# A change to a kernel

A Trainium2 kernel in raw Bass for eight cores. Each change is traced through the code before it is run; then its result is given, and at the end why.

## The inputs

From the reference program:

~~~python
D_MODEL = 1024
BATCH = 1
SEQ = 512
DEPTH = 1
N_MEM = 256
EPS = 1e-6
D_RNN = D_MODEL
LRU_BLOCKS = 8
LRU_BLOCK = D_RNN // LRU_BLOCKS
LRU_C = 8.0
CONV_W = 4
FOX_HEADS = 8
FOX_HEAD_DIM = D_MODEL // FOX_HEADS
D_FOX = FOX_HEADS * FOX_HEAD_DIM
Q_BLOCK = 128
MEM_HEADS = 4
MEM_HEAD_DIM = D_MODEL // MEM_HEADS
D_MEMATT = MEM_HEADS * MEM_HEAD_DIM
N_BRANCH = 3
D_FF = 4 * D_MODEL
OFF_LRU = 0
OFF_Q = OFF_LRU + D_RNN
OFF_K = OFF_Q + D_FOX
OFF_V = OFF_K + D_FOX
OFF_MQ = OFF_V + D_FOX
OFF_GATE = OFF_MQ + D_MEMATT
OFF_F = OFF_GATE + N_BRANCH * D_MODEL
N_IN = OFF_F + FOX_HEADS
kernel_name = 'hybrid_rglru_fox_memory_block'
_drawn_inputs = setup_inputs
def setup_inputs(seed: int = 0) -> dict:
    key = jax.random.key(seed)
    ks = jax.random.split(key, 26)
    f32 = jnp.float32
    def nrm(k, shape, fan_in):
        return jax.random.normal(k, shape, f32) * (fan_in ** -0.5)
    def gain(k):
        return 1.0 + 0.02 * jax.random.normal(k, (DEPTH, D_MODEL), f32)
    def small(k, shape):
        return 0.01 * jax.random.normal(k, shape, f32)
    a_c = jax.random.uniform(ks[8], (DEPTH, D_RNN), f32, minval=0.9, maxval=0.999)
    a0 = a_c ** (1.0 / LRU_C)
    lru_lambda = jnp.log(a0) - jnp.log1p(-a0)
    return {
        'x': jax.random.normal(ks[0], (BATCH, SEQ, D_MODEL), f32),
        'mem': jax.random.normal(ks[1], (BATCH, N_MEM, D_MODEL), f32),
        'g_mix_pre': gain(ks[2]),
        'w_in': nrm(ks[3], (DEPTH, D_MODEL, N_IN), D_MODEL),
        'conv_w': nrm(ks[4], (DEPTH, CONV_W, D_RNN), CONV_W),
        'conv_b': small(ks[5], (DEPTH, D_RNN)),
        'w_r': nrm(ks[6], (DEPTH, LRU_BLOCKS, LRU_BLOCK, LRU_BLOCK), LRU_BLOCK),
        'b_r': small(ks[7], (DEPTH, LRU_BLOCKS, LRU_BLOCK)),
        'w_i': nrm(ks[9], (DEPTH, LRU_BLOCKS, LRU_BLOCK, LRU_BLOCK), LRU_BLOCK),
        'b_i': small(ks[10], (DEPTH, LRU_BLOCKS, LRU_BLOCK)),
        'lru_lambda': lru_lambda,
        'b_f': jax.random.uniform(ks[11], (DEPTH, FOX_HEADS), f32, minval=1.0, maxval=6.0),
        'g_mem': gain(ks[12]),
        'w_mem_kv': nrm(ks[13], (DEPTH, D_MODEL, 2 * D_MEMATT), D_MODEL),
        'b_gate': small(ks[14], (DEPTH, N_BRANCH, D_MODEL)),
        'w_pa': nrm(ks[15], (DEPTH, D_RNN, D_MODEL), D_RNN),
        'w_pb': nrm(ks[16], (DEPTH, D_FOX, D_MODEL), D_FOX),
        'w_pc': nrm(ks[17], (DEPTH, D_MEMATT, D_MODEL), D_MEMATT),
        'w_o': nrm(ks[18], (DEPTH, D_MODEL, D_MODEL), D_MODEL),
        'g_mix_post': gain(ks[19]),
        'g_mlp_pre': gain(ks[20]),
        'w_up': nrm(ks[21], (DEPTH, D_MODEL, D_FF), D_MODEL),
        'w_down': nrm(ks[22], (DEPTH, D_FF, D_MODEL), D_FF),
        'g_mlp_post': gain(ks[23]),
    }
def setup_inputs(seed=0):
    import zlib
    import numpy as np
    out = dict(_drawn_inputs(seed))
    spreads = {}
    factors = {'g_mix_pre': 3.254,
     'b_r': 64.0,
     'b_i': 64.0,
     'g_mem': 8.0,
     'b_gate': 24.585,
     'g_mix_post': 10.343,
     'g_mlp_pre': 43.203,
     'g_mlp_post': 61.891,
     'conv_b': 8.0}
    for name, (base, spread) in spreads.items():
        noise = np.random.default_rng([zlib.crc32(name.encode()), seed]).standard_normal(out[name].shape)
        drawn = base * np.exp(spread * noise) if base else spread * noise
        out[name] = __import__('jax').numpy.asarray(drawn.astype(out[name].dtype))
    for name, factor in factors.items():
        out[name] = (out[name] * factor).astype(out[name].dtype)
    return out
~~~

## The kernel

This version passes the check below. Parts that the changes do not touch are left out, as marked.

~~~python
# ... lines 1 to 3 stand in the diff
import concourse.mybir as mybir
F32 = mybir.dt.float32
F32R = mybir.dt.float32r
ALU = mybir.AluOpType
ACT = mybir.ActivationFunctionType
AX = mybir.AxisListType
NCORES = 8
P = 128
T = 512
OWN = T // NCORES
NT = T // P
D = 1024
KD = D // P
HALF = D // 2
NM = 256
MT = NM // P
HEADS = 8
MEM_HEADS = 4
CONV_W = 4
# ... lines 23 to 26 left out
OFF_F = 8 * D
FOX_SCALE = float(D // HEADS) ** -0.5
MEM_SCALE = float(D // MEM_HEADS) ** -0.5
MASKED = -1e30
LOG1P_TERMS = (1 / 15, 1 / 13, 1 / 11, 1 / 9, 1 / 7, 1 / 5, 1 / 3)
def four(name):
    return [(name, i) for i in range(4)]
UPS, DOWNS = ("up0", "up1", "up2", "up3"), ("dn0", "dn1", "dn2", "dn3")
BESIDE = four("q")[2:] + four("mq") + four("gc") + four("ga")
BESIDE_LRU = [BESIDE[b:b + 1] if b < 2 else BESIDE[2 * b - 2:2 * b] for b in range(KD)]
# ... lines 37 to 50 stand in the diff
    buffer, since = {}, {}
    for n in numbers:
        buffer[n] = min(free_at, key=lambda b: (free_at[b], b))
        since[n] = free_at[buffer[n]]
        free_at[buffer[n]] = n
    return buffer, since
BUFFER, SINCE = assign(STREAMED, {b: LATE_BUFFERS.get(b, FREE_AT_FIRST) for b in range(18)})
# ... lines 58 to 60 left out
LOAD_ORDER = sorted((n for n in range(len(SLOTS)) if n not in LRU_SLOTS[LRU_RAWS:]), key=lambda n: (SINCE[n], n))
RAW_BUFS = 1 + max(BUFFER.values())
USES = {n: sum(BUFFER[m] == BUFFER[n] for m in BUFFER if m < n) + 1 for n in BUFFER}
GEMMS = ("q", "mq", "gc", "ga", "gb", "pa", "pc", "pb", "wo")
BANK = {g: n % 2 for n, g in enumerate(GEMMS)}
GATES, BRANCHES = ("gc", "ga", "gb"), ("pa", "pc", "pb")
NATS = ("q", "mq", "yc")
NAT_BANK = (2, 3, 7)
WMK_BANK = (4, 5, 6, 7)
WMV_BANK = 4
WK_BANK = (2, 3, 1)
S_BANK = (4, 5, 6, 7)
# ... lines 73 to 75 left out
HID_BANK = (4, 5, 4, 5)
DN_BANK = 1
SUM_BANK, SQUARE_BANK = 6, 7
FILL_BANK = 1
# ... lines 80 to 88 stand in the diff
    STEPS += [("forget", 0)] if _b == 0 else [("lru_gates", _b - 1)]
    STEPS += BESIDE_LRU[_b][:1]
    STEPS += [("soft", 0)] if _b == 0 else []
    STEPS += [("roots", n) for n, batch in enumerate(SCAN_BATCHES) if batch[-1] == _b - 1]
    STEPS += BESIDE_LRU[_b][1:]
# ... lines 94 to 107 stand in the diff
STEPS += four("pb")[1:] + [("branch", "pb")] + four("wo")
STEPS += [("post", 0), ("row_sum", 0), ("row_sum", 1), ("turn_u2", 0)] + four("up0")
for _c, _next in enumerate(("up1", "up2", "dn0", "dn1")):
    if _c == 3:
        STEPS += four("up3")
    STEPS += [("relu", _c)] + four(_next)[:1] + [("hidden", _c)] + four(_next)[1:]
STEPS += four("dn2") + four("dn3") + [("norm_out", 0), ("row_sum", 2)]
GAIN_BANK = 6
TURN_BANK = (4, 2, 6, 4, 2, 2)
# ... lines 117 to 122 stand in the diff
    def __call__(self, ins):
        self.n += 1
        ins.then_inc(self.sem, 1)
        self.eng.wait_ge(self.sem, self.n)
def build_program():
    nc = bass.Bass("TRN2", target_bir_lowering=False)
    dram = lambda name, shape: nc.dram_tensor(name, shape, F32, kind="ExternalInput").ap()
    x_win = dram("x_win", [NT, P, D])
    x_own_in = dram("x_own", [P, HALF])
    mem_rows = dram("mem", [MT, P, D])
# ... lines 133 to 145 stand in the diff
    with ctx:
        KB = 1024
        base = -(-nc.sbuf_base // 32) * 32
        ctx.enter_context(nc.sbuf_tensor("arena", [P, 206 * 256], F32))
        def at(name, kib, shape, dt=F32):
            return nc.alloc_sbuf_tensor_at(name, [P] + shape, dt, offset=base + int(kib * KB))
        def sem(name):
            return ctx.enter_context(nc.semaphore(name))
        RAW, LRU_W, LRU_HI, UT, U, F, PR, XC, XCT, RR, GATE, OWNST, YA, YC, YB, QT, MQT, NAT, MERGED, CONST = (
            0, 64, 72, 80, 112, 128, 160, 168, 170, 174, 176, 182, 184, 186, 188, 190, 192, 194, 198, 200)
        SLOT_AT = [RAW + 8 * b for b in range(8)] + [LRU_W, LRU_HI, U, U + 8, PR, F, F + 8, UT + 24, F + 16, F + 24]
        raw = [at(f"raw{b}", kib, [2 * D]) for b, kib in enumerate(SLOT_AT)]
        LRU_AT = (LRU_W, LRU_W + 4, YC)
        lru_raw = [at(f"lru_raw{b}", kib, [D]) for b, kib in enumerate(LRU_AT)]
        lru_lo = [at(f"lru_lo{b}", kib, [D], F32R) for b, kib in enumerate(LRU_AT)]
        lru_hi = [at(f"lru_hi{b}", LRU_HI + 4 * b, [D], F32R) for b in range(2)]
        uT = at("uT", UT, [2, KD, T], F32R)
        u = at("u", U, [NT, D])
# ... lines 164 to 178 stand in the diff
        mqT = at("mqT", MQT, [KD, OWN])
        qT = at("qT", QT, [KD, OWN])
        wri_raw = at("wri_raw", PR, [KD, 2, P])
        xc = [at(f"xc{n}", kib, [T]) for n, kib in enumerate((XC, XCT + 2))]
        lru_r = at("lru_r", RR, [T])
        RING_AT = [F + 6 * s for s in range(LRU_RING)]
        lru_t = [at(f"lru_t{s}", kib, [T]) for s, kib in enumerate(RING_AT)]
        lru_x = [at(f"lru_x{s}", kib + 2, [T]) for s, kib in enumerate(RING_AT)]
        lru_a = [at(f"lru_a{s}", kib + 4, [T]) for s, kib in enumerate(RING_AT)]
        tri = at("tri", PR, [T])
        head_of = at("head_of", XCT + 2, [T])
        head_of_r = at("head_of_r", XCT + 2, [T], F32R)
        valid_row = at("valid_row", RR, [T])
        c_hi = at("c_hi", XCT, [T], F32R)
        c_lo = at("c_lo", RR, [T], F32R)
        f_row = at("f_row", XCT, [T])
        fox_q = at("fox_q", F, [2, KD, T], F32R)
        fox_p = at("fox_p", PR, [4, T])
        fox_pT = at("fox_pT", F, [2, NT, T], F32R)
        fox_mixed = at("fox_mixed", F + 16, [KD, T])
        gate = at("gate", GATE, [3, HALF])
        ya = at("ya", YA, [KD, OWN])
        yb = at("yb", YB, [KD, OWN])
        yc = at("yc", YC, [KD, OWN])
        prod = nat[1]
        merged = at("merged", MERGED, [HALF])
        x_own = at("x_own_sb", XC, [HALF])
        g_post = at("g_post", OWNST, [HALF])
        g_pre2 = at("g_pre2", MQT, [HALF])
        g_post2 = at("g_post2", YA, [HALF])
        h1 = at("h1", UT, [HALF])
        u2 = at("u2", UT + 2, [HALF])
        branch = at("branch", UT + 4, [HALF])
        u2T = at("u2T", UT + 6, [KD, OWN])
        mg = at("mg", UT + 8, [KD, OWN])
        hidden = at("hidden", UT + 12, [4, KD, OWN])
        relu = nat
# ... lines 216 to 229 stand in the diff
        eps = stat[:, 0, 15:16]
        rows = at("rows", CONST + 4.625, [4, 8])
        ps = ctx.enter_context(nc.psum_tensor("ps", [P, 8, HALF], F32))
        landed = [sem(f"landed{b}") for b in range(RAW_BUFS)]
# ... lines 234 to 237 left out
        g_mix_landed, g_mix_spread, g_mix_ready, g_mem_landed, params_landed, bias_landed = (
            sem("g_mix_landed"), sem("g_mix_spread"), sem("g_mix_ready"), sem("g_mem_landed"), sem("params_landed"), sem("bias_landed"))
        consts_ready, eps_ready = sem("consts_ready"), sem("eps_ready")
# ... lines 241 to 243 left out
        nat_ready, nat_turned, nat_used = sem("nat_ready"), sem("nat_turned"), sem("nat_used")
# ... lines 245 to 247 left out
        mem_q_hi, mem_q_lo = sem("mem_q_hi"), sem("mem_q_lo")
# ... lines 249 to 255 left out
        scan_t, scan_a, scan_xa, scan_root, scan_in, scanned, ya_ready = (
            sem("scan_t"), sem("scan_a"), sem("scan_xa"), sem("scan_root"), sem("scan_in"), sem("scanned"), sem("ya_ready"))
# ... lines 258 to 281 left out
        def heads_view(bank):
            return ps[:, bank].rearrange("p (k n) -> p k n", n=OWN)
# ... lines 284 to 292 left out
        def _(sp):
            def load(n):
# ... lines 295 to 311 left out
                elif b in (16, 17) and USES[n] == 1:
                    sp.wait_ge(*used("wv", 3))
# ... lines 314 to 328 left out
            sp.dma_start(y_out, branch[:]).then_inc(stored, 16)
            sp.wait_ge(stored, 16)
        @block.gpsimd
# ... lines 332 to 338 stand in the diff
                            pattern=[[-1, P]], channel_multiplier=1).then_inc(consts_ready, 1)
            q = slice(0, OWN)
            link(G.memset(pair[:], 0.0))
            for h in range(2):
                half = pair[:, h * OWN:(h + 1) * OWN]
                for b in (0, -OWN):
                    link(G.affine_select(out=half, in_=half, compare_op=ALU.not_equal, fill=1.0, base=b,
                                         pattern=[[-1, OWN]], channel_multiplier=1))
            link(G.memset(causal[q], 0.0))
            G.affine_select(out=causal[q], in_=causal[q], compare_op=ALU.is_ge, fill=MASKED, base=0,
                            pattern=[[-1, OWN]], channel_multiplier=1).then_inc(consts_ready, 1)
            def spread(dst, row, landed_sem):
                for h in range(2):
                    half = row[:, h * HALF:(h + 1) * HALF]
                    pool.dma_start(dst[h * OWN:(h + 1) * OWN], half.partition_broadcast(OWN)[:, 0]).then_inc(landed_sem, 16)
            for name, i in STEPS:
                if (name, i) == ("lru", 0):
                    pool.wait_ge(xc_begun, 1)
                    pool.dma_start(g_mem_all[:], gains["g_mem"].partition_broadcast(P)[:, 0]).then_inc(g_mem_landed, 16)
                    for g in GATES:
                        b = "abc".index(g[1])
                        spread(gate[:, GATES.index(g)], b_gate_in[b:b + 1], bias_landed)
                elif name == "roots":
                    for b in SCAN_BATCHES[i]:
# ... lines 363 to 365 left out
                        G.tensor_tensor(lru_x[s][:], lru_x[s][:], lru_t[s][:], ALU.mult).then_inc(scan_in, 1)
                elif name == "mem_scores":
# ... lines 368 to 370 left out
                    pool.dma_start(valid_row[0:HEADS], valid_row_in).then_inc(valid_landed, 16)
# ... lines 372 to 377 left out
                    G.affine_select(out=head_of[0:HEADS], in_=head_of[0:HEADS], compare_op=ALU.is_ge, fill=0.0,
                                    base=OWN - 1, pattern=[[-1, T]], channel_multiplier=OWN).then_inc(fox_consts, 1)
                elif name == "u_hl" and i == NT - 1:
                    pool.wait_ge(fs_done, 4)
                    link(G.tensor_copy(u_hl[:, 0, i], u[:, i]))
                    G.tensor_tensor(u_hl[:, 1, i], u[:, i], u_hl[:, 0, i].bitcast(F32), ALU.subtract).then_inc(u_hl_lo_pool, 1)
                elif (name, i) == ("gate", "gb"):
                    pool.wait_ge(*used("gb", 3))
# ... lines 386 to 389 left out
        def _(act):
            A = nc.scalar.activation
            link = Link(act, act_link)
            def split(b):
# ... lines 394 to 396 left out
                A(lru_hi[b % 2][:], lru_raw[b % LRU_RAWS][:], ACT.Copy).then_inc(lru_w_hi, 1)
            def norm(n):
                src = u[:, X_TILE[n]] if n < NT else mem_in[:, n - NT]
# ... lines 400 to 402 left out
                if n == NT:
                    act.wait_ge(nat_turned, 1)
                A(squares[:] if n < NT else ps[:, 2:4].rearrange("p b n -> p (b n)"), src, ACT.Square, accum_out=stat[:, 0, n:n + 1]).then_inc(norm_sum, 1)
# ... lines 406 to 408 left out
                A(stat[:, 2, n:n + 1], stat[:, 0, n:n + 1], ACT.Sqrt, scale=1.0 / D, bias=eps).then_inc(norm_std, 1)
            def high(n):
                bank = TURN_BANK[n]
                src = ps[:, bank:bank + 2].rearrange("p b (k n) -> p (b k) n", n=P)
# ... lines 413 to 417 left out
                dst = uT[:, 0, :, X_TILE[n] * P:(X_TILE[n] + 1) * P] if n < NT else memT[:, 0, :, (n - NT) * P:(n - NT + 1) * P]
                A(dst, src, ACT.Copy).then_inc(turned_hi, 1)
            def row_norm(n, src, ready, value):
                act.wait_ge(ready, value)
# ... lines 422 to 432 stand in the diff
                    norm(i)
                elif name == "gain":
                    act.wait_ge(g_mix_spread, 1)
                    A(g_mix_all[:], ps[:, GAIN_BANK:GAIN_BANK + 2].rearrange("p b n -> p (b n)"), ACT.Copy).then_inc(g_mix_ready, 1)
                elif name == "split":
                    split(i)
                elif name == "high_low":
                    high(i)
                elif name == "nat" and i != "yc":
                    n = NATS.index(i)
                    act.wait_ge(*used(i, 3))
                    A(nat[n % 2][:], ps[:, BANK[i]], ACT.Copy, scale=(FOX_SCALE, MEM_SCALE)[n]).then_inc(nat_ready, 1)
                elif name == "nat_turn":
                    n = NATS.index(i)
                    act.wait_ge(nat_turned, n + 1)
                    A(chunks((qT, mqT, yc)[n][:]), turned_view(NAT_BANK[n]), ACT.Copy).then_inc(nat_used, 1)
                elif name == "gate":
                    b = GATES.index(i)
                    act.wait_ge(gate_in, b + 1)
                    A(gate[:, b], gate[:, b], ACT.Tanh, scale=0.5).then_inc(gate_ready, 1)
                elif name == "branch" and i == "pb":
                    for h in range(2):
                        act.wait_ge(mg_turned, h + 1)
                        A(chunks(mg[:])[:, 2 * h:2 * h + 2], turned_half(MG_BANK[h]), ACT.Copy, scale=0.5).then_inc(mg_ready, 1)
                elif name == "post":
                    nc.scalar.preload_act_table(ACT.Sqrt)
                    row_norm(0, ps[:, BANK["wo"]], *used("wo", 3))
                    row_norm(1, h1[:], h1_ready, 1)
# ... lines 461 to 467 stand in the diff
                    A(f_row[0:2 * HEADS], ps[0:2 * HEADS, 6], ACT.Copy).then_inc(f_copied, 1)
                elif name == "soft":
                    nc.scalar.preload_act_table(ACT.Exp)
                    act.wait_ge(soft_in, 1)
                    link(A(soft[:, 1], soft[:, 0], ACT.Abs))
                    A(soft[:, 2], soft[:, 1], ACT.Exp, scale=-1.0).then_inc(soft_exp, 1)
                elif name == "lru":
# ... lines 475 to 478 left out
                        act.wait_ge(ri_done, i - 1)
                        act.wait_ge(lru_ix, i - 1)
                    A(xc[i % 2][:], ps[:, 4 + i % 2], ACT.Identity, scale=cols[:, CW + CONV_W - 1, i:i + 1],
# ... lines 482 to 490 stand in the diff
                        A(mem_p[:, b], ps[:, 2, b * NM:(b + 1) * NM], ACT.Exp, bias=rows[:, 1, b:b + 1],
                          accum_out=rows[:, 2, b:b + 1]).then_inc(ms_exp, 1)
                elif name == "mem_hl":
                    act.wait_ge(ms_done, 1)
                    A(mem_hl[:, 0, i], mem_in[:, i], ACT.Copy).then_inc(mem_hl_hi, 1)
                elif name == "mem_turn":
                    act.wait_ge(mt_done, 1)
                    A(mem_pT[:, 0], ps[:, 3].rearrange("p (j n) -> p j n", n=NM), ACT.Copy).then_inc(mt_hi, 1)
                elif name == "mem_mix":
                    act.wait_ge(mm_done, i + 1)
                    A(mem_mixed[:, 2 * i:2 * i + 2], mixed_view(i), ACT.Copy).then_inc(mm_ready, 1)
                elif name == "lru_gates":
# ... lines 503 to 508 left out
                    if i >= LRU_RING:
                        act.wait_ge(ya_ready, i - LRU_RING + 1)
# ... lines 511 to 513 left out
                    A(lru_r[:], ps[:, 6], ACT.Tanh, scale=0.5, bias=cols[:, BR, i:i + 1]).then_inc(r_tanh, 1)
                    A(lru_x[s][:], ps[:, 7], ACT.Tanh, scale=0.5, bias=cols[:, BI, i:i + 1]).then_inc(lru_gated, 1)
                    act.wait_ge(r_tanh, i + 1)
                    A(lru_a[s][:], lru_r[:], ACT.Exp, scale=slope[:, 1, i:i + 1], bias=slope[:, 1, i:i + 1]).then_inc(scan_a, 1)
                    A(lru_t[s][:], lru_r[:], ACT.Tanh, scale=slope[:, 0, i:i + 1], bias=slope[:, 0, i:i + 1]).then_inc(scan_t, 1)
                elif name == "roots":
                    nc.scalar.preload_act_table(ACT.Sqrt)
                    for b in SCAN_BATCHES[i]:
                        act.wait_ge(scan_t, b + 1)
                        A(lru_t[b % LRU_RING][:], lru_t[b % LRU_RING][:], ACT.Sqrt, scale=0.25).then_inc(scan_root, 1)
# ... lines 524 to 527 left out
                elif name == "wk":
                    if i == 0:
                        act.wait_ge(*used("wmv", 3))
                    for h in (2 * i, 2 * i + 1):
                        act.wait_ge(*((slot_used, number + 1) if h % 2 else (fox_q_done, i + 1)))
                        A(fox_q[:, 0, :, h * OWN:(h + 1) * OWN], heads_view(WK_BANK[h % 3]), ACT.Copy).then_inc(fox_q_hi, 1)
# ... lines 534 to 537 left out
                elif name == "u_hl" and i < NT - 1:
                    act.wait_ge(fs_done, 4)
                    A(u_hl[:, 0, i], u[:, i], ACT.Copy).then_inc(u_hl_hi, 1)
                elif name == "prob_turn":
                    act.wait_ge(ft_done, i + 1)
                    A(fox_pT[:, 0, :, i * P:(i + 1) * P], ps[:, S_BANK[i]].rearrange("p (j n) -> p j n", n=P),
                      ACT.Copy).then_inc(ft_hi, 1)
                elif name == "mix" and i % 2 == 0:
                    act.wait_ge(mix_done, i + 1)
                    A(fox_mixed[:, i], ps[:, 4 + i % 4], ACT.Copy).then_inc(mix_a, 1)
                elif name == "yb":
                    act.wait_ge(yb_turned, i + 1)
                    A(chunks(yb[:])[:, i], ps[:, S_BANK[i], HALF // 2:HALF // 2 + P].rearrange("p (s n) -> p s n", n=OWN),
                      ACT.Copy).then_inc(yb_ready, 1)
                elif name == "turn_u2":
                    for h in range(2):
                        act.wait_ge(u2_turned, h + 1)
                        A(chunks(u2T[:])[:, 2 * h:2 * h + 2], turned_half(U2_BANK[h]), ACT.Copy).then_inc(u2T_ready, 1)
                elif name == "hidden":
                    act.wait_ge(hid_turned, i + 1)
                    A(chunks(hidden[:, i]), turned_view(HID_BANK[i]), ACT.Square).then_inc(hid_ready, 1)
        @block.vector
        def _(dve):
            V = nc.vector
            link = Link(dve, dve_link)
            def low(hi_sem, value, dst, src, hi, lo_sem):
                dve.wait_ge(hi_sem, value)
                V.tensor_tensor(dst, src, hi.bitcast(F32), ALU.subtract).then_inc(lo_sem, 1)
            def norm(n):
                x = u[:, X_TILE[n]] if n < NT else mem_in[:, n - NT]
                gain, there, value = (g_mix_all, g_mix_ready, 1) if n < NT else (g_mem_all, g_mem_landed, 16)
# ... lines 569 to 575 left out
            def high_low(n):
                src = turned_bank(n)
                dst, t = (uT, X_TILE[n]) if n < NT else (memT, n - NT)
# ... lines 579 to 594 left out
            def gate_sum(g):
# ... lines 596 to 598 left out
                V.tensor_tensor(gate[:, b], gate[:, b], ps[:, BANK[g]], ALU.add).then_inc(gate_in, 1)
# ... lines 600 to 612 left out
            def post():
                dve.wait_ge(late_landed, 16 * 7)
                rstd = row_rstd(0)
                link(V.scalar_tensor_tensor(out=branch[:], in0=ps[:, BANK["wo"]], scalar=rstd, in1=g_post[:], op0=ALU.mult,
                                            op1=ALU.mult))
                V.tensor_tensor(h1[:], branch[:], x_own[:], ALU.add).then_inc(h1_ready, 1)
# ... lines 619 to 622 left out
            def relu_out(c):
                dve.wait_ge(slot_used, NUMBER[UPS[c], 3] + 1)
# ... lines 625 to 627 left out
            def norm_out():
# ... lines 629 to 631 left out
                V.tensor_tensor(branch[:], branch[:], h1[:], ALU.add).then_inc(y_ready, 1)
# ... lines 633 to 648 left out
            for name, i in STEPS:
# ... lines 650 to 652 left out
                elif name == "split":
                    n = i % LRU_RAWS
                    low(lru_w_hi, i + 1, lru_lo[n][:], lru_raw[n][:], lru_hi[i % 2][:], lru_w_lo)
                elif name == "own":
                    dve.wait_ge(turned, 1)
                    V.tensor_copy(own[:], turned_bank(0)[:, :, P - OWN:P]).then_inc(own_ready, 1)
                elif name == "high_low":
                    high_low(i)
                elif name == "gate":
                    gate_sum(i)
                elif name == "branch":
                    branch_sum(i)
                elif (name, i) == ("nat", "yc"):
                    dve.wait_ge(*used("wmv", 3))
                    dve.wait_ge(nat_turned, 1)
                    V.tensor_copy(nat[0][:].rearrange("p (b n) -> p b n", b=2),
                                  ps[:, WMV_BANK:WMV_BANK + 2, 0:NM]).then_inc(nat_ready, 1)
                elif name == "yb":
                    dve.wait_ge(*used("wv", i))
                    V.tensor_copy(nat[0][:, i * P:(i + 1) * P], ps[:, S_BANK[i], 0:P]).then_inc(yb_nat, 1)
                elif name == "post":
                    post()
                elif name == "relu":
                    relu_out(i)
# ... lines 677 to 683 stand in the diff
                    convolve(i)
                elif name == "soft":
                    link(V.tensor_copy(soft[:, 0, 0:KD], cols[:, LAM]))
                    dve.wait_ge(f_turned, 1)
                    logits = soft[:, 0, KD:NSP].rearrange("p (t h) -> p t h", h=HEADS)
                    parts = ps[:, 7, 0:2 * NT * HEADS].rearrange("p (t w h) -> p t w h", w=2, h=HEADS)
                    link(V.tensor_tensor(logits, parts[:, :, 0], bf[:], ALU.add))
# ... lines 691 to 694 left out
                    link(V.tensor_tensor(soft[:, 6], soft[:, 6], soft[:, 5], ALU.add))
                    V.tensor_tensor(decay[:], soft[:, 6, KD:NSP].rearrange("p (t h) -> p t h", h=HEADS),
                                    valid_col[:].unsqueeze(2).broadcast_to([P, NT, HEADS]), ALU.mult).then_inc(decay_ready, 1)
                    V.tensor_scalar(slope[:, 0], soft[:, 6, 0:KD], LRU_C / 4, None, ALU.mult)
# ... lines 699 to 705 stand in the diff
                    V.tensor_scalar(rows[:, 1, 0:2], rows[:, 0, 0:2], -1.0, None, ALU.mult).then_inc(ms_max, 1)
                    dve.wait_ge(ms_exp, 2)
                    link(V.reciprocal(rows[:, 0, 2:4], rows[:, 2, 0:2]))
                    for b in range(2):
                        V.tensor_scalar(mem_p[:, b], mem_p[:, b], rows[:, 0, 2 + b:3 + b], None, ALU.mult).then_inc(ms_p, 1)
                elif name == "mem_hl":
                    low(mem_hl_hi, i + 1, mem_hl[:, 1, i], mem_in[:, i], mem_hl[:, 0, i], mem_hl_lo)
                elif name == "mem_turn":
                    low(mt_hi, 1, mem_pT[:, 1], ps[:, 3].rearrange("p (j n) -> p j n", n=NM), mem_pT[:, 0], mt_lo)
                elif name == "lru_gates":
# ... lines 716 to 723 left out
                elif name == "states":
                    for b in SCAN_BATCHES[i]:
                        scan(b)
                    for b in SCAN_BATCHES[i]:
                        dve.wait_ge(scanned, b + 1)
                        V.tensor_copy(ya[:, b], lru_t[b % LRU_RING][:, T - OWN:T]).then_inc(ya_ready, 1)
# ... lines 730 to 732 left out
                elif name == "decay":
# ... lines 734 to 741 left out
                    V.tensor_tensor(c_lo[h], valid_row[h], c_hi[h].bitcast(F32), ALU.subtract).then_inc(c_ready, 1)
# ... lines 743 to 763 left out
        def _(pe):
            mm = nc.tensor.matmul
            def product(dst, lhs, rhs, start, stop):
                mm(dst, lhs(0), rhs(0), start=start, stop=False)
                mm(dst, lhs(0), rhs(1), start=False, stop=False)
                return mm(dst, lhs(1), rhs(0), start=False, stop=stop)
            def half_gemm(n, rows_k, bank, first, last):
                pe.wait_ge(*slot_landed(n))
                for kk in range(2):
                    for h in range(2):
                        c = kk * D + h * HALF
                        ins = mm(ps[h * OWN:(h + 1) * OWN, bank], rows_k[:, kk], raw[BUFFER[n]][:, c:c + HALF],
                                 start=first and kk == 0, stop=last and kk == 1)
                ins.then_inc(slot_used, 1)
            def by_halves(bank, k, w, rows_k, start, stop):
                for m in range(2):
# ... lines 780 to 785 stand in the diff
                pe.wait_ge(normed, n + 1)
                if n == 2:
                    pe.wait_ge(g_mix_ready, 1)
                elif n == 3:
# ... lines 790 to 794 left out
                for k in range(KD):
                    ins = nc.tensor.transpose(ps[:, bank + k // 4, (k % 4) * P:(k % 4 + 1) * P],
                                              src[:, k * P:(k + 1) * P], ident[:])
                ins.then_inc(turned, 1)
            def fill(place):
                for _ in range(FILL[place]):
                    mm(ps[:, FILL_BANK, 0:P], ident[:], ident[:], start=True, stop=True)
            def turn_blocks(src, bank, blocks):
                for n, j in enumerate(blocks):
                    ins = nc.tensor.transpose(ps[:, bank, n * P:(n + 1) * P], src[:, j * P:(j + 1) * P], ident[:])
                return ins
            OF_ROWS = {"q": (own, own_ready, 1), "mq": (own, own_ready, 1), "gc": (own, own_ready, 1), "ga": (own, own_ready, 1),
                       "gb": (own, own_ready, 1), "pc": (yc, nat_used, 3), "pa": (ya, ya_ready, KD), "pb": (yb, yb_ready, 2),
                       "wo": (mg, mg_ready, 1)}
            BANK_READ = {"gc": (nat_ready, 1), "ga": (nat_ready, 2), "gb": (gate_in, 1), "pa": (gate_in, 2), "pc": (gate_in, 3),
                         "pb": (merged_ready, 1), "wo": (merged_ready, 2)}
            pe.wait_ge(consts_ready, 3)
            for name, i in STEPS:
                number = NUMBER.get((name, i))
                if name == "wmv":
# ... lines 815 to 821 stand in the diff
                        for h in range(2):
                            for s in range(2):
                                c = kk * D + (2 * s + h) * NM
                                ins = mm(ps[s * OWN:(s + 1) * OWN, WMV_BANK + h, 0:NM], mem_mixed[:, k, 2 * s + h],
                                         raw[BUFFER[number]][:, c:c + NM], start=k == 0, stop=k == KD - 1)
                    ins.then_inc(slot_used, 1)
                elif name in GEMMS:
# ... lines 829 to 832 left out
                            pe.wait_ge(*BANK_READ[name])
                    elif name == "pb" and i == 1:
                        pe.wait_ge(ready, 4)
                    elif name == "wo" and i == 1:
# ... lines 837 to 845 stand in the diff
                    pe.wait_ge(nat_ready, n + 1)
                    if n == 0:
                        pe.wait_ge(turned_lo, 3)
                    elif n == 1:
                        pe.wait_ge(norm_sum, NT + MT)
                    turn_blocks(nat[n % 2], NAT_BANK[n], range(4)).then_inc(nat_turned, 1)
                elif (name, i) == ("branch", "pb"):
# ... lines 853 to 876 left out
                elif name == "forget":
                    pe.wait_ge(wf_lo, 1)
                    for k in range(KD):
                        for w in range(2):
                            ins = mm(ps[0:2 * HEADS, 6], wf[:, k].rearrange("p w h -> p (w h)"), uT[:, w, k],
                                     start=k == 0 and w == 0, stop=k == KD - 1 and w == 1)
                    ins.then_inc(f_done, 1)
                elif name == "soft":
                    pe.wait_ge(f_copied, 1)
                    for t in range(NT):
                        ins = nc.tensor.transpose(ps[:, 7, t * 2 * HEADS:(t + 1) * 2 * HEADS],
                                                  f_row[0:2 * HEADS, t * P:(t + 1) * P], ident[0:2 * HEADS, 0:2 * HEADS])
                    ins.then_inc(f_turned, 1)
                elif name == "wmk":
# ... lines 891 to 897 left out
                    for k in range(KD):
                        for d in range(2):
                            c = d * D + k * P
# ... lines 901 to 911 stand in the diff
                    pe.wait_ge(ms_p, 2)
                    for j in range(MT):
                        for b in range(2):
                            ins = nc.tensor.transpose(ps[:, 3, j * NM + b * P:j * NM + (b + 1) * P],
                                                      mem_p[:, b, j * P:(j + 1) * P], ident[:])
                    ins.then_inc(mt_done, 1)
                elif name == "mem_mix":
# ... lines 919 to 923 left out
                    for kk in range(2):
                        k = 2 * i + kk
                        for j in range(MT):
                            ins = product(ps[:, 2 + i % 2, kk * NM:(kk + 1) * NM], lambda w: mem_hl[:, w, j, k * P:(k + 1) * P],
                                          lambda w: mem_pT[:, w, j], j == 0, j == MT - 1)
                    ins.then_inc(mm_done, 1)
                elif name == "wv":
# ... lines 931 to 986 left out
                elif name == "scores":
# ... lines 988 to 992 left out
                    dst = ps[:, S_BANK[i]]
# ... lines 994 to 997 left out
                    mm(dst[:, T - OWN:T], pair[0:OWN], causal[0:OWN], start=False, stop=True).then_inc(fs_done, 1)
# ... lines 999 to 1014 left out
                elif name == "row_sum":
# ... lines 1016 to 1018 left out
                    mm(ps[:, SUM_BANK, i:i + 1], pair[:], stat[:, 0, 8 + i:9 + i], start=True, stop=True).then_inc(r_total, 1)
# ... lines 1020 to 1031 left out
def columns_of(w):
    return w.reshape(KD, P, 2, 4, P).transpose(3, 1, 2, 0, 4).reshape(4, P, 2 * D)
def kernel(**inputs):
    from concourse.bass_utils import run_bass_kernel_spmd
    a = {name: np.asarray(v) for name, v in inputs.items()}
    x, w_in, w_kv, w_up, w_down = a["x"][0], a["w_in"][0], a["w_mem_kv"][0], a["w_up"][0], a["w_down"][0]
    w_z = lambda off: w_in[:, off:off + D]
    slots = {"mq": rows_of(w_z(OFF_MQ)), "q": rows_of(w_z(OFF_Q)),
             "wmk": rows_of(w_kv[:, :D].T), "wmv": rows_of(w_kv[:, D:]),
             "wk": rows_of(w_z(OFF_K).T), "wv": columns_of(w_z(OFF_V)),
             "pa": rows_of(a["w_pa"][0]), "pb": rows_of(a["w_pb"][0]), "pc": rows_of(a["w_pc"][0]),
             "wo": rows_of(a["w_o"][0])}
    for b, g in enumerate(("ga", "gb", "gc")):
# ... lines 1045 to 1048 left out
    by_block = lambda v: v.reshape(KD, P).T
    table = [by_block(a["conv_w"][0, w]) for w in range(CONV_W)] + [by_block(a["conv_b"][0]), a["b_r"][0].T, a["b_i"][0].T,
                                                                   by_block(a["lru_lambda"][0])]
    same = {
        "mem": a["mem"][0].reshape(MT, P, D),
# ... lines 1054 to 1065 stand in the diff
        end = (core + 1) * OWN
        window = np.zeros((T, D), np.float32)
        window[T - end:] = x[:end]
        valid = np.zeros(T, np.float32)
        valid[T - end:] = 1
# ... lines 1071 to 1078 stand in the diff
~~~

## The check

Each version is built for the chip and then run in the instruction-level simulator with its race detector on. The run must end, and the outputs must be finite and agree with the reference within bounds. A version can fail by a data race, a semaphore race, a deadlock, NaN or inf, wrong values, a read of memory that it has not written, or a refusal by the build. The simulator fills memory that was never written with NaN and refuses most reads of bytes that still belong to an earlier tile.

## Change 1, to the kernel above

~~~diff
--- before.py
+++ after.py
@@ -1,3 +1,4 @@
+import itertools
 from contextlib import ExitStack
 import numpy as np
 import concourse.bass as bass
@@ -37,14 +38,15 @@
 SLOTS = four("q")[:2]
 for _b in range(KD):
     SLOTS += [("lru", _b)] + BESIDE_LRU[_b]
-SLOTS += four("wmk") + four("pa") + four("gb") + four("wmv") + four("wk") + four("pc") + four("wv") + four("pb") + four("wo")
+SLOTS += [("gb", 0), ("wmk", 0), ("gb", 1)] + four("wmk")[1:] + [("gb", 2)] + four("pa") + [("gb", 3)]
+SLOTS += four("wmv") + four("wk") + four("pc") + four("wv") + four("pb") + four("wo")
 SLOTS += four("up0") + four("up1") + four("up2") + four("dn0") + four("up3") + four("dn1") + four("dn2") + four("dn3")
 NUMBER = {key: n for n, key in enumerate(SLOTS)}
 LRU_SLOTS = [n for n, key in enumerate(SLOTS) if key[0] == "lru"]
 STREAMED = [n for n, key in enumerate(SLOTS) if key[0] != "lru"]
 STREAM_ROW = {n: j for j, n in enumerate(STREAMED)}
 FREE_AT_FIRST = -1.0
-LATE_BUFFERS = {8: NUMBER["gb", 2] + 0.5, 9: NUMBER["gb", 2] + 0.5, 10: NUMBER["pc", 1] + 0.5, 11: NUMBER["pc", 1] + 0.5,
+LATE_BUFFERS = {8: NUMBER["pa", 3] + 0.5, 9: NUMBER["pa", 3] + 0.5, 10: NUMBER["pc", 1] + 0.5, 11: NUMBER["pc", 1] + 0.5,
                 12: NUMBER["pc", 2] + 0.5, 13: NUMBER["pc", 3] + 0.5, 14: NUMBER["pc", 3] + 0.5, 15: NUMBER["pc", 3] + 0.5,
                 16: NUMBER["wv", 3] + 0.5, 17: NUMBER["wv", 3] + 0.5}
 def assign(numbers, free_at):
@@ -80,9 +82,9 @@
 FILL = {"post": 2, "first_sum": 9, "second_sum": 4, "turned": 4}
 SCAN_BATCHES = ((0, 1), (2, 3), (4, 5), (6, 7))
 LRU_RING = 4
-STEPS = [("gain", 0), ("norm", 0), ("norm", 1), ("turn", 0), ("own", 0), ("norm", 2), ("q", 0), ("turn", 1), ("norm", 3), ("turn", 2)]
-STEPS += [("high_low", 0), ("q", 1), ("turn", 3), ("high_low", 1), ("split", 0), ("high_low", 2), ("high_low", 3), ("params", 0)]
-STEPS += [("split", 1)]
+STEPS = [("norm", 0), ("gain", 0), ("norm", 1), ("turn", 0), ("own", 0), ("norm", 2), ("turn", 1), ("high_low", 0), ("norm", 3)]
+STEPS += [("turn", 2), ("high_low", 1), ("q", 0), ("turn", 3), ("high_low", 2), ("split", 0), ("high_low", 3), ("params", 0)]
+STEPS += [("q", 1), ("split", 1)]
 for _b in range(KD):
     STEPS += [("lru", _b)] + {2: [("nat_turn", "q")], 4: [("nat_turn", "mq")]}.get(_b, [])
     STEPS += [("split", _b + 2)] if _b + 2 < KD else []
@@ -94,14 +96,12 @@
     STEPS += [("states", n) for n, batch in enumerate(SCAN_BATCHES) if batch[-1] == _b - 2]
     STEPS += {1: [("nat", "q")], 2: [("mem_norms", 0)], 3: [("nat", "mq")], 5: [("gate", "gc")],
               7: [("gate", "ga")]}.get(_b, [])
-STEPS += [("turn", 4), ("lru_gates", KD - 1), ("high_low", 4), ("wmk", 0), ("roots", 3), ("states", 3), ("wmk", 1), ("turn", 5), ("high_low", 5)]
-STEPS += four("wmk")[2:]
-STEPS += [("mem_q", i) for i in range(MEM_HEADS)]
-STEPS += [("pa", 0), ("mem_scores", 0)] + four("pa")[1:] + [("mem_hl", 0), ("mem_hl", 1), ("mem_turn", 0), ("branch", "pa")]
-STEPS += four("gb")[:2] + [("mem_mix", 0), ("mem_mix", 1)] + four("gb")[2:3] + [("mem_mix", 2), ("mem_mix", 3)] + four("gb")[3:]
-STEPS += [("gate", "gb"), ("decay", 0)] + four("wmv") + four("wk")[:1] + [("nat", "yc")]
-STEPS += four("wk")[1:2] + [("nat_turn", "yc")] + four("wk")[2:]
-STEPS += [("scores", b) for b in range(4)] + [("pc", 0), ("pc", 1)] + [("u_hl", j) for j in range(NT)]
+STEPS += [("turn", 4), ("high_low", 4), ("lru_gates", KD - 1), ("gb", 0), ("wmk", 0), ("mem_q", 0), ("turn", 5), ("roots", 3), ("gb", 1)]
+STEPS += [("wmk", 1), ("mem_q", 1), ("high_low", 5), ("wmk", 2), ("states", 3), ("wmk", 3), ("mem_q", 2), ("mem_q", 3), ("gb", 2)]
+STEPS += [("mem_scores", 0)] + four("pa")[:3] + [("mem_hl", 0), ("mem_hl", 1), ("mem_turn", 0), ("pa", 3), ("branch", "pa")]
+STEPS += [("mem_mix", i) for i in range(4)] + [("gb", 3), ("gate", "gb"), ("decay", 0)] + four("wmv") + [("wk", 0), ("nat", "yc")]
+STEPS += [("wk", 1), ("nat_turn", "yc"), ("scores", 0), ("wk", 2), ("scores", 1), ("wk", 3), ("scores", 2), ("scores", 3)]
+STEPS += four("pc")[:2] + [("u_hl", j) for j in range(NT)]
 STEPS += [("prob_turn", b) for b in range(3)] + [("pc", 2), ("prob_turn", 3), ("pc", 3)]
 STEPS += [("mix", 0), ("mix", 1), ("branch", "pc")] + [("mix", k) for k in range(2, KD)]
 STEPS += four("wv")[:2] + [("yb", 0)] + four("wv")[2:3] + [("yb", 1)] + four("wv")[3:] + [("yb", 2)] + four("pb")[:1] + [("yb", 3)]
@@ -117,6 +117,7 @@
 X_TILE = (3, 0, 1, 2)
 CW, CB, BR, BI, LAM = 0, 4, 5, 6, 7
 N_COLS = LAM + 1
+N_PARAMS = N_COLS * KD + KD * HEADS + NT * HEADS + NT + NCORES
 class Link:
     def __init__(self, eng, sem):
         self.eng, self.sem, self.n = eng, sem, 0
@@ -133,13 +134,9 @@
     stream = dram("stream", [len(STREAM_ROW), P, 2 * D])
     lru_w = dram("lru_w", [KD, P, D])
     wri_in = dram("w_ri", [P, 2 * D])
-    wf_in = dram("w_f", [P, KD * HEADS])
-    cols_in = dram("cols", [P, N_COLS * KD])
-    bf_in = dram("b_f", [P, NT * HEADS])
+    params_in = dram("params", [P, N_PARAMS])
     b_gate_in = dram("b_gate", [3, D])
-    valid_col_in = dram("valid_col", [P, NT])
     valid_row_in = dram("valid_row", [HEADS, T])
-    keep_in = dram("keep", [P, NCORES])
     gains = {g: dram(g, [1, D]) for g in ("g_mix_pre", "g_mem", "g_mix_post", "g_mlp_pre", "g_mlp_post")}
     y_out = nc.dram_tensor("y", [P, HALF], F32, kind="ExternalOutput").ap()
     ctx = ExitStack()
@@ -164,15 +161,15 @@
         u_hl = at("u_hl", UT, [2, NT, D], F32R)
         own = at("own", OWNST, [KD, OWN])
         g_mix_all = at("g_mix_all", F, [D])
-        g_mix_row = at("g_mix_row", F + 4, [D])
-        ones = at("ones", F + 12, [P])
+        g_mix_row = at("g_mix_row", F + 4, [HALF])
         g_mem_all = at("g_mem_all", F + 20, [D])
         squares = at("squares", F + 8, [D])
         nat = [at(f"nat{n}", NAT + 2 * n, [HALF]) for n in range(2)]
         mem_in = at("mem_in", F + 24, [MT, D])
         memT = at("memT", LRU_W, [2, KD, NM], F32R)
         mem_hl = at("mem_hl", LRU_W, [2, MT, D], F32R)
-        mem_q = at("mem_q", F, [2, KD, NM], F32R)
+        mem_q_hi_all = at("mem_q_hi_all", F, [KD, NM], F32R)
+        mem_q_lo_half = [at(f"mem_q_lo_half{h}", kib, [KD // 2, NM], F32R) for h, kib in enumerate((F + 8, NAT))]
         mem_mixed = at("mem_mixed", F + 16, [KD, MEM_HEADS, OWN])
         mem_pT = at("mem_pT", PR + 4, [2, MT, NM], F32R)
         mem_p = at("mem_p", XCT, [2, NM])
@@ -216,14 +213,14 @@
         ident = at("ident", CONST, [P])
         pair = at("pair", CONST + 0.75, [P])
         causal = at("causal", CONST + 1.25, [OWN])
-        cols = at("cols_sb", CONST + 1.5, [N_COLS, KD])
-        wf_raw = at("wf_raw", CONST + 2, [KD, HEADS])
+        params = at("params", CONST + 5.25, [N_PARAMS])
+        ends = list(itertools.accumulate((0, N_COLS * KD, KD * HEADS, NT * HEADS, NT, NCORES)))
+        cols, wf_raw, bf, valid_col, keep = (params[:, a:b] for a, b in itertools.pairwise(ends))
+        cols, wf_raw, bf = (v.rearrange("p (a b) -> p a b", b=KD) for v in (cols, wf_raw, bf))
+        ones = at("ones", CONST + 4.75, [P])
         wf = at("wf", CONST + 2.25, [KD, 2, HEADS], F32R)
         NSP = KD + NT * HEADS
         soft = at("soft", CONST + 2.75, [7, NSP])
-        bf = at("bf", CONST + 4, [NT, HEADS])
-        valid_col = at("valid_col_sb", CONST + 4.125, [NT])
-        keep = at("keep_sb", CONST + 4.15625, [NCORES])
         decay = at("decay", CONST + 4.1875, [NT, HEADS])
         slope = at("slope", CONST + 4.3125, [2, KD])
         stat = at("stat", CONST + 4.375, [4, 16])
@@ -332,7 +329,7 @@
         def _(pool):
             G = nc.gpsimd
             link = Link(pool, pool_link)
-            G.memset(ones[0:1], 1.0).then_inc(consts_ready, 1)
+            G.memset(ones[0:OWN + 1], 1.0).then_inc(consts_ready, 1)
             G.memset(eps, EPS).then_inc(eps_ready, 1)
             link(G.memset(ident[:], 0.0))
             G.affine_select(out=ident[:], in_=ident[:], compare_op=ALU.not_equal, fill=1.0, base=0,
@@ -422,11 +419,10 @@
                 A(ps[:, SQUARE_BANK], src, ACT.Square, accum_out=stat[:, 0, 8 + n:9 + n]).then_inc(r_sum, 1)
                 act.wait_ge(r_total, n + 1)
                 A(stat[:, 2, 8 + n:9 + n], ps[:, SUM_BANK, n:n + 1], ACT.Sqrt, scale=1.0 / D, bias=eps).then_inc(r_std, 1)
+            for h in range(2):
+                act.dma_start(g_mix_row[h * OWN:h * OWN + 1], gains["g_mix_pre"][:, h * HALF:(h + 1) * HALF]).then_inc(g_mix_landed, 16)
             nc.scalar.preload_act_table(ACT.Sqrt)
-            act.dma_start(g_mix_row[0:1], gains["g_mix_pre"]).then_inc(g_mix_landed, 16)
-            for dst, src in ((cols[:].rearrange("p c k -> p (c k)"), cols_in), (wf_raw[:].rearrange("p k h -> p (k h)"), wf_in),
-                             (bf[:].rearrange("p t h -> p (t h)"), bf_in), (valid_col[:], valid_col_in), (keep[:], keep_in)):
-                act.dma_start(dst, src).then_inc(params_landed, 16)
+            act.dma_start(params[:], params_in).then_inc(params_landed, 16)
             for name, i in STEPS:
                 number = NUMBER.get((name, i))
                 if name == "norm":
@@ -461,7 +457,7 @@
                 elif name == "norm_out":
                     row_norm(2, ps[:, DN_BANK], slot_used, NUMBER["dn3", 3] + 1)
                 elif name == "params":
-                    act.wait_ge(params_landed, 16 * 5)
+                    act.wait_ge(params_landed, 16)
                     A(wf[:, :, 0], wf_raw[:], ACT.Copy).then_inc(wf_hi, 1)
                 elif name == "forget":
                     act.wait_ge(f_done, 1)
@@ -482,9 +478,9 @@
                       bias=cols[:, CB, i:i + 1]).then_inc(xc_begun, 1)
                 elif name == "mem_q":
                     if i == 0:
-                        act.wait_ge(ya_ready, KD)
+                        act.wait_ge(ya_ready, KD - 2)
                     act.wait_ge(*used("wmk", i))
-                    A(mem_q[:, 0, :, i * OWN:(i + 1) * OWN], heads_view(WMK_BANK[i]), ACT.Copy).then_inc(mem_q_hi, 1)
+                    A(mem_q_hi_all[:, :, i * OWN:(i + 1) * OWN], heads_view(WMK_BANK[i]), ACT.Copy).then_inc(mem_q_hi, 1)
                 elif name == "mem_scores":
                     act.wait_ge(ms_max, 1)
                     for b in range(2):
@@ -677,7 +673,7 @@
                 elif name == "norm_out":
                     norm_out()
                 elif name == "params":
-                    dve.wait_ge(params_landed, 16 * 5)
+                    dve.wait_ge(params_landed, 16)
                     low(wf_hi, 1, wf[:, :, 1], wf_raw[:], wf[:, :, 0], wf_lo)
                     V.tensor_scalar(cols[:, BR:BI + 1], cols[:, BR:BI + 1], 0.5, None, ALU.mult)
                 elif name == "lru":
@@ -699,7 +695,11 @@
                     V.tensor_scalar(slope[:, 1], soft[:, 6, 0:KD], -LRU_C / 2, None, ALU.mult).then_inc(slope_ready, 1)
                 elif name == "mem_q":
                     c = slice(i * OWN, (i + 1) * OWN)
-                    low(mem_q_hi, i + 1, mem_q[:, 1, :, c], heads_view(WMK_BANK[i]), mem_q[:, 0, :, c], mem_q_lo)
+                    if i == 0:
+                        dve.wait_ge(nat_turned, 2)
+                    for h in range(2):
+                        k = slice(h * KD // 2, (h + 1) * KD // 2)
+                        low(mem_q_hi, i + 1, mem_q_lo_half[h][:, :, c], heads_view(WMK_BANK[i])[:, k], mem_q_hi_all[:, k, c], mem_q_lo)
                 elif name == "mem_scores":
                     dve.wait_ge(ms_done, 1)
                     link(V.reduce_max(rows[:, 0, 0:2], ps[:, 2].rearrange("p (b n) -> p b n", n=NM), axis=AX.X))
@@ -780,6 +780,8 @@
                     ins = mm(ps[m * OWN:(m + 1) * OWN, bank, k * OWN:(k + 1) * OWN], w[:, m * OWN:(m + 1) * OWN], rows_k,
                              start=start, stop=stop)
                 return ins
+            def mem_q_part(w, k):
+                return mem_q_lo_half[k // 4][:, k % 4] if w else mem_q_hi_all[:, k]
             def turn(n):
                 bank = TURN_BANK[n]
                 src = u[:, X_TILE[n]] if n < NT else mem_in[:, n - NT]
@@ -815,7 +817,7 @@
                     pe.wait_ge(*slot_landed(number))
                     pe.wait_ge(mm_ready, i + 1)
                     if i == 0:
-                        pe.wait_ge(mem_q_lo, MEM_HEADS)
+                        pe.wait_ge(mem_q_lo, 2 * MEM_HEADS)
                         pe.wait_ge(mt_lo, 1)
                     for kk in range(2):
                         k = 2 * i + kk
@@ -837,9 +839,10 @@
                         pe.wait_ge(ready, 2)
                     half_gemm(number, rows_t[:, 2 * i:2 * i + 2], BANK[name], i == 0, i == 3)
                 elif name == "gain":
-                    pe.wait_ge(g_mix_landed, 16)
+                    pe.wait_ge(g_mix_landed, 32)
                     for h in range(2):
-                        ins = mm(ps[:, GAIN_BANK + h], ones[0:1], g_mix_row[0:1, h * HALF:(h + 1) * HALF], start=True, stop=True)
+                        r = slice(h * OWN, h * OWN + 1)
+                        ins = mm(ps[:, GAIN_BANK + h], ones[r], g_mix_row[r], start=True, stop=True)
                     ins.then_inc(g_mix_spread, 1)
                 elif name == "nat_turn":
                     n = NATS.index(i)
@@ -901,11 +904,11 @@
                             ins = by_halves(WMK_BANK[i], k, raw[BUFFER[number]][:, c:c + P], mqT[:, 2 * i + d], d == 0, d == 1)
                     ins.then_inc(slot_used, 1)
                 elif name == "mem_scores":
-                    pe.wait_ge(mem_q_lo, MEM_HEADS)
+                    pe.wait_ge(mem_q_lo, 2 * MEM_HEADS)
                     pe.wait_ge(turned_lo, NT + MT)
                     for b in range(2):
                         for k in range(KD):
-                            ins = product(ps[:, 2, b * NM:(b + 1) * NM], lambda w: mem_q[:, w, k, b * P:(b + 1) * P],
+                            ins = product(ps[:, 2, b * NM:(b + 1) * NM], lambda w: mem_q_part(w, k)[:, b * P:(b + 1) * P],
                                           lambda w: memT[:, w, k], k == 0, k == KD - 1)
                     ins.then_inc(ms_done, 1)
                 elif name == "mem_turn":
@@ -1054,12 +1057,10 @@
         "stream": np.stack([slots[name][i] for name, i in SLOTS if name != "lru"]),
         "lru_w": w_z(0).reshape(KD, P, KD, P).transpose(2, 1, 0, 3).reshape(KD, P, D),
         "w_ri": np.stack([a["w_r"][0], a["w_i"][0]]).transpose(2, 1, 0, 3).reshape(P, 2 * D),
-        "w_f": w_in[:, OFF_F:].reshape(KD, P, HEADS).transpose(1, 0, 2).reshape(P, KD * HEADS),
-        "cols": np.concatenate(table, axis=1),
-        "b_f": np.tile(a["b_f"], (P, NT)),
         "b_gate": a["b_gate"][0],
         **{g: a[g] for g in ("g_mix_pre", "g_mem", "g_mix_post", "g_mlp_pre", "g_mlp_post")},
     }
+    table += [w_in[:, OFF_F:].reshape(KD, P, HEADS).transpose(1, 0, 2).reshape(P, KD * HEADS), np.tile(a["b_f"], (P, NT))]
     same = {name: np.ascontiguousarray(v) for name, v in same.items()}
     in_maps = []
     for core in range(NCORES):
@@ -1071,8 +1072,8 @@
         before = np.zeros(NCORES, np.float32)
         before[NCORES - core:] = 1
         in_maps.append({**same, "x_win": window.reshape(NT, P, D), "x_own": np.concatenate(np.split(x[end - OWN:end], 2, axis=1)),
-                        "valid_col": np.ascontiguousarray(valid.reshape(NT, P).T),
-                        "valid_row": np.tile(valid, (HEADS, 1)), "keep": np.tile(before, (P, 1))})
+                        "params": np.concatenate(table + [valid.reshape(NT, P).T, np.tile(before, (P, 1))], axis=1),
+                        "valid_row": np.tile(valid, (HEADS, 1))})
     nc = build_program()
     r = run_bass_kernel_spmd(nc, in_maps, core_ids=list(range(NCORES)))
     return np.concatenate([np.concatenate(np.split(r.results[core]["y"], 2), axis=1) for core in range(NCORES)])[None]
~~~

### Trace

1. Hunks in order.
 - Import of `itertools`.
 - `SLOTS`: `gb` is spread among `wmk` and `pa`. `LATE_BUFFERS` 8 and 9 move to `pa3 + 0.5`.
 - Opening `STEPS`: `norm 0` precedes `gain`; `q0`, `q1`, `high_low` move. The middle is reordered (`gb`, `wmk`, `mem_q`, `mem_mix`), and `scores` are mixed with `wk`.
 - `N_PARAMS`, one `params` DRAM tensor, one DMA, waits of 16.
 - `g_mix_row` becomes `[HALF]` on partitions 0 and 64; `ones` moves to CONST+4.75.
 - `mem_q` splits into `mem_q_hi_all` (F) and two low halves (F+8, NAT).
 - `ya_ready` wait KD-2; `mem_q_lo` waits 8; `gain` reads two rows, waits 32; host packing follows.

2. Constants space. `params` has 64+64+32+4+8 = 172 floats = 688 B. CONST is 200 KiB, so it spans 205.25 KiB = 210176 B to 210864 B, and the arena ends at 206·1024 = 210944 B: 80 B spare. `ones` takes 4.75..5.25. `rows` is 4·8·4 = 128 B from 4.625, ending at 4.75. `stat` takes 4.375..4.625. No overlap.

3. Params views. `ends` = 0, 64, 128, 160, 164, 172, giving five pairs. `cols` 64 → [8, 8], `wf_raw` 64 → [8, 8], `bf` 32 → [4, 8]; HEADS equals KD, so `b=KD` is right for all three. The host `table` starts as 8 pieces of 8 columns, then gains `w_f` (64) and the `b_f` tile (32). Each core adds 4 valid columns and 8 keep columns. Order and total match. One DMA gives 16, and both `params` waits ask for 16.

4. Gain. Two DMAs of 16 on `g_mix_landed`, wait 32: only both complete can meet it. Rows written are 0 and 64; `r = slice(h*OWN, h*OWN+1)` reads exactly those. `G.memset(ones[0:OWN + 1], 1.0)` fills 0..64. `consts_ready` gets three increments and PE waits 3 before any step. Both operands start at partition 64, a legal row position, with K=1. Could two row tiles meet in one bank? The outputs are banks 6 and 7, so no. Bank 6 is next written by `turn(2)`, which waits `g_mix_ready`. `g_mix_row` ends at F+6, below `squares` at F+8.

5. Opening order. Does ACT deadlock with `norm 0` ahead of `gain`? The printed ACT norm uses Square and Sqrt results; DVE's norm is the one waiting on `g_mix_ready`. ACT reaches `gain` next, and PE's `gain` needs only the DMA. Then `turn0` needs `normed` 1, ACT `high(0)` needs the turn, and DVE `high_low 0` needs `turned_hi`; all precede `norm 3` on their queues. Apart from DVE's `norm 0`, which waits for the later `gain`, every edge here points backward, and `gain` needs nothing from DVE. PE takes slots 0 (`q0`), 1 (`q1`), then 2 (`lru0`), as `SLOTS` has them.

6. Slot numbers. `ga3` is 23, then gb0 24, wmk0 25, gb1 26, wmk1..3 27..29, gb2 30, pa0..3 31..34, gb3 35, wmv 36..39, wk 40..43, pc 44..47. PE runs gb0, wmk0, gb1, wmk1, wmk2, wmk3, gb2, pa0, pa1, pa2, pa3, gb3, wmv, wk, pc: identical. So every `used(name, i)` names the right count.

7. Buffer assignment. With eight buffers, gb0 inherits gc0's (free at 13), wmk0 14, gb1 16, wmk1 17, wmk2 19, wmk3 20, gb2 22, pa0 23, pa1 24, pa3 26, gb3 27, wmv0 28, wmv3 31, wk0 32, wk2 34. Then wk3 sees 34.5 and takes buffer 8, pc0 buffer 9. Those areas (64..80 KiB) hold `mem_hl`, read until `mem_mix 3`, which now runs after pa3 and before gb3. Could SP wait there while PE needs a later load? Slots 24..35 all have a SINCE of at most 27 and sort earlier, so no cycle. The first-use wait for buffers 8 and 9 is not printed. The old order already had `mem_mix 3` between gb2 and gb3, so a wait on the mixes, or on a slot from gb3 on, stays adequate; the printed code does not settle which it is.

8. `mem_q` against the LRU ring. Slots lie at F+6s: slot 0 F..F+6, slot 1 F+6..F+12, slot 2 from F+12. The new writes are high F..F+8 (8·256·4 B) and low half 0 at F+8..F+12, so only slots 0 and 1. Blocks 4 and 5 are their last owners. `ya_ready` ≥ 6 follows copies 0..5, each after `scanned`. Blocks 6 and 7 use F+12..F+24, untouched. DVE writes its low parts after `mem_q_hi`, hence after that wait. `states 2` runs at `_b` = 7, before `mem_q 0`, so the wait can be met.

9. Low half 1 at NAT: 4·256·4 = 4 KiB, 194..198, exactly `nat0` and `nat1`, ending at MERGED. Are they still being read? DVE waits `nat_turned` 2, after both transposes. When are they overwritten? `prod = nat[1]` could first be written in DVE's `branch pa`, after DVE's own `ms_done` wait, which follows all score matmuls. `nat[0]` is rewritten at `nat yc`, later still. Indices: h=0 gives k 0..3, h=1 gives 4..7; `k // 4`, `k % 4` match. Increments are 2 per i, 8 total, and both printed waits ask for 8.

10. Middle order. ACT: high_low 4, lru_gates 7, mem_q 0, roots 3, mem_q 1, high_low 5. PE: turn 4, lru_gates 7, gb0, wmk0, turn 5, gb1, wmk1. DVE: high_low 4, lru_gates 7, mem_q 0, mem_q 1, high_low 5, states 3. `mem_q 1` needs wmk1, behind `turn 5`, whose inputs come from earlier steps. `states 3` needs `roots 3`, already issued by ACT, and `pa` needs `ya_ready` 8 only afterwards. No printed cycle. Waits of `wmk` (891-897) are left out; banks 4..7 keep their order after `lru_gates 7`.

11. Open `gb` group in bank 0. Does a `start=True` hit bank 0 between gb0 and gb3? Writers are wmk 4..7, turn 5 2 and 3, scores 2, mem_turn 3, mem_mix 2 and 3, pa 1. None is bank 0, so its written bits survive.

12. Mem tail. `mem_hl` overwrites `memT` after `ms_done`. `mem_mixed` (F+16..24) lies over slots 2 and 3; PE's `pa` waited `ya_ready` 8 before `mem_mix`, so those scans are done. PE's `mem_turn` before `pa3` waits only `ms_p`.

13. Scores among wk. `scores 0` goes to bank 4 and `scores 1` to 5, both read by `nat yc`; PE waited `nat_ready` 3 at `nat_turn yc`. WK banks 2, 3, 1 do not meet 4..7. `fox_p` at PR replaces `tri`, used in `decay` earlier. Is a cycle possible? If PE's `scores 0` waited for all eight heads of `fox_q`, PE could not reach wk2, and ACT's heads 4..7 need wk2. That wait (988-992) is left out. Each row tile of 128 holds two heads, so a per-tile count of 2i+2 suffices and is met by wk0. Nothing printed shows a larger one. Bank 7 for `scores 3` needs `nat_used` 3, which ACT gives before its `scores 0`.

14. Weighing. No fault appears in the printed lines. The riskiest new access is the `mem_q` write over ring slots 0 and 1 while blocks 6 and 7 are live, closed by `act.wait_ge(ya_ready, KD - 2)`; the NAT half is closed by `dve.wait_ge(nat_turned, 2)`. The remaining doubt is the hidden wait of `scores 0`, a possible deadlock. The forecast is a pass.

Verdict before the run: it passes the check (chance of passing: 81 in 100).

### Result

The version passed the check. It also gave the right result on a Trainium2 chip.

## Why change 1 passed

A near version read memory that it had not written, or went out of bounds:

~~~text
RuntimeError: Attempt to read data for sbuf tensor wf_raw_136 (id: 100) accessed memory that's potentially conflicting with
  - params_142 (line 147, 
~~~

From that version to this one:

~~~diff
--- before.py
+++ after.py
@@ -1,2 +1,3 @@
+import itertools
 from contextlib import ExitStack
 import numpy as np
@@ -117,5 +118,5 @@
 CW, CB, BR, BI, LAM = 0, 4, 5, 6, 7
 N_COLS = LAM + 1
-N_PARAMS = N_COLS * KD + KD * HEADS + NT * HEADS + 2 * NT + NCORES
+N_PARAMS = N_COLS * KD + KD * HEADS + NT * HEADS + NT + NCORES
 class Link:
     def __init__(self, eng, sem):
@@ -213,14 +214,12 @@
         pair = at("pair", CONST + 0.75, [P])
         causal = at("causal", CONST + 1.25, [OWN])
-        cols = at("cols_sb", CONST + 5.25, [N_COLS, KD])
-        wf_raw = at("wf_raw", CONST + 5.5, [KD, HEADS])
+        params = at("params", CONST + 5.25, [N_PARAMS])
+        ends = list(itertools.accumulate((0, N_COLS * KD, KD * HEADS, NT * HEADS, NT, NCORES)))
+        cols, wf_raw, bf, valid_col, keep = (params[:, a:b] for a, b in itertools.pairwise(ends))
+        cols, wf_raw, bf = (v.rearrange("p (a b) -> p a b", b=KD) for v in (cols, wf_raw, bf))
+        ones = at("ones", CONST + 4.75, [P])
         wf = at("wf", CONST + 2.25, [KD, 2, HEADS], F32R)
         NSP = KD + NT * HEADS
         soft = at("soft", CONST + 2.75, [7, NSP])
-        bf = at("bf", CONST + 5.75, [NT, HEADS])
-        valid_col = at("valid_col_sb", CONST + 5.875, [NT])
-        keep = at("keep_sb", CONST + 5.90625, [NCORES])
-        params = at("params", CONST + 5.25, [N_PARAMS])
-        ones = at("ones", CONST + 4.75, [P])
         decay = at("decay", CONST + 4.1875, [NT, HEADS])
         slope = at("slope", CONST + 4.3125, [2, KD])
@@ -1074,5 +1073,5 @@
         before[NCORES - core:] = 1
         in_maps.append({**same, "x_win": window.reshape(NT, P, D), "x_own": np.concatenate(np.split(x[end - OWN:end], 2, axis=1)),
-                        "params": np.concatenate(table + [valid.reshape(NT, P).T, np.zeros((P, NT), np.float32), np.tile(before, (P, 1))], axis=1),
+                        "params": np.concatenate(table + [valid.reshape(NT, P).T, np.tile(before, (P, 1))], axis=1),
                         "valid_row": np.tile(valid, (HEADS, 1))})
     nc = build_program()
~~~

The place most likely to break is the packing of five small tensors into one. One DMA, `act.dma_start(params[:], params_in)`, now writes the bytes that `cols`, `wf_raw`, `bf`, `valid_col` and `keep` read. It holds because those five are slices of the one tensor: `cols, wf_raw, bf, valid_col, keep = (params[:, a:b] for a, b in itertools.pairwise(ends))`. Writer and readers then share one name.

The near version allocated `wf_raw` at `CONST + 5.5` and `params` at `CONST + 5.25` over the same bytes. The DMA wrote under `params`. The first read under `wf_raw` was refused, and the message names both: `wf_raw_136` "potentially conflicting with" `params_142`. The addresses themselves agreed: 64 columns from 5.25 KiB end at 5.5 KiB. The fault is therefore one of ownership of the bytes, and the rule comes from the message and the check's statement about bytes of another tile. No Trainium skill page states it.

The widths also match: 64 + 64 + 32 + 4 + 8 = 172 in `N_PARAMS`, in `ends` and in the host's concatenation. The near version's extra `NT` columns of zeros were padding that its separate `keep` address needed.

The trace in hindsight. The forecast was right. Step 3 decided it: the readers are views of `params`, with matching widths, order and the wait of 16. It checked layout and never said that separate names over those bytes would be refused. Steps 8 and 9 close the `mem_q` risks over the ring and NAT.

Steps 7, 10 and 13 rested on left-out lines: the first-use wait of buffers 8 and 9, the `wmk` waits, and the count that `scores 0` awaits. The pass in the simulator and the right result on the chip settle that none of them deadlocked or gave wrong values there.

To carry over. When several small tensors are merged into one DMA in raw Bass, check that every reader is a slice of the tensor the DMA writes, not a separate allocation at the same address, and that widths and order match the host packing.
